# A change to a kernel

A Trainium2 kernel in raw Bass. Each change is traced through the code before it is run; then its result is given, and at the end why.

## The inputs

From the reference program:

~~~python
D_MODEL = 1024
BATCH = 1
SEQ = 1024
DEPTH = 2
N_META = 16
HEAD_DIM = 64
RWKV_HEADS = 8
RWKV_WIDTH = RWKV_HEADS * HEAD_DIM
DECAY_LORA = 64
ICLR_LORA = 64
GATE_LORA = 160
GN_EPS = 64e-5
MLA_HEADS = 8
QK_NOPE_DIM = 64
QK_ROPE_DIM = 32
V_HEAD_DIM = 64
Q_LORA_RANK = 256
KV_LORA_RANK = 256
ROPE_THETA = 10000.0
ATTN_BLOCK = 128
MLA_WIDTH = MLA_HEADS * V_HEAD_DIM
D_FF = 2816
CONV_WIDTH = 3
N_BRANCHES = 2
RWKV_COLS = 3 * RWKV_WIDTH + DECAY_LORA + ICLR_LORA + GATE_LORA
MLA_COLS = Q_LORA_RANK + KV_LORA_RANK + QK_ROPE_DIM
GATE_COLS = N_BRANCHES * D_MODEL
IN_COLS = RWKV_COLS + MLA_COLS + GATE_COLS
DEEPNORM_ALPHA = float((2 * DEPTH) ** 0.25)
DEEPNORM_BETA = float((8 * DEPTH) ** -0.25)
LN_EPS = 1e-5
RMS_EPS = 1e-6
kernel_name = "hybrid_rwkv7_mla_convffn_deepnorm"
~~~

The reference program's inputs, by name, type and shape:

~~~text
x: float32 [1, 1024, 1024]
meta_tokens: float32 [16, 1024]
ln_in_g: float32 [1024]
ln_in_b: float32 [1024]
w_in: float32 [2, 1024, 4416]
mu_shift: float32 [2, 1824]
w0: float32 [2, 512]
w_lora_up: float32 [2, 64, 512]
a0: float32 [2, 512]
a_lora_up: float32 [2, 64, 512]
g_lora_up: float32 [2, 160, 512]
k_k: float32 [2, 512]
k_a: float32 [2, 512]
r_k: float32 [2, 8, 64]
lnx_g: float32 [2, 512]
lnx_b: float32 [2, 512]
q_norm_g: float32 [2, 256]
w_uq: float32 [2, 256, 768]
kv_norm_g: float32 [2, 256]
w_uk: float32 [2, 256, 512]
w_uv: float32 [2, 256, 512]
w_proj_rwkv: float32 [2, 512, 1024]
w_proj_mla: float32 [2, 512, 1024]
w_out: float32 [2, 1024, 1024]
ln1_g: float32 [2, 1024]
ln1_b: float32 [2, 1024]
w_up: float32 [2, 1024, 5632]
conv_w: float32 [2, 3, 5632]
conv_b: float32 [2, 5632]
w_down: float32 [2, 2816, 1024]
ln2_g: float32 [2, 1024]
ln2_b: float32 [2, 1024]
~~~

## The kernel

This version passes the check below. Parts that the changes do not touch are left out, as marked.

~~~python
import itertools
import math
from contextlib import ExitStack
import concourse.bass as bass
from concourse import mybir
F32 = mybir.dt.float32
F32R = mybir.dt.float32r
ACT = mybir.ActivationFunctionType
ALU = mybir.AluOpType
AX = mybir.AxisListType
P = 128
DM = 1024
# ... lines 13 to 17 left out
NB = 3
NW = 348
TP = NB * NW
# ... lines 21 to 34 left out
RT = RW // P
# ... lines 36 to 59 left out
NBL = CH // SB
# ... lines 61 to 70 left out
    def __init__(self, sem, credit=0, step=1):
        self.sem, self.credit, self.step = sem, credit, step
    def of(self, n):
        return n * self.step + self.credit * self.step
# ... lines 75 to 78 left out
        self.sem, self.names, self.per, self.at = sem, list(names), len(names), 0
# ... lines 80 to 82 left out
    def did(self, ins, name):
        assert self.names[self.at] == name, (self.names[self.at], name)
        self.at = (self.at + 1) % self.per
        ins.then_inc(self.sem, 1)
    def of(self, i, name, back=0):
        value = i * self.per + (1 - back) * self.per + self.names.index(name) + 1
        assert not isinstance(value, int) or value > 0, (i, name, back)
        return value
class Phase:
# ... lines 92 to 95 left out
    def __enter__(self):
        self.stack = ExitStack()
        self.sems = [self.stack.enter_context(self.nc.semaphore(n, num=self.FIRST + i)) for i, n in enumerate(self.names)]
        self.block_cm = self.nc.Block()
        self.block = self.block_cm.__enter__()
# ... lines 101 to 107 left out
def build(nc, a, out):
    ds = bass.ds
    cursor = [0]
    def place(name, shape, dt, at):
        n = 4
        for s in shape[1:]:
            n *= s
        t = nc.alloc_sbuf_tensor_at(name, shape, dt, offset=at)
        cursor[0] = at + (n + 31) // 32 * 32
        return t
    def after(name, shape, dt=F32):
        return place(name, shape, dt, cursor[0])
    cursor[0] = 16512
# ... lines 121 to 123 left out
    w_at = cursor[0]
    w_raw = [after(f"w_raw{i}", [P, 1024]) for i in range(2)]
    w_hi, w_lo = [], []
    for i in range(2):
        w_hi.append(after(f"w_hi{i}", [P, 1024], F32R))
        w_lo.append(after(f"w_lo{i}", [P, 1024], F32R))
# ... lines 130 to 135 stand in the diff
    causal = after("causal", [CH, CH])
    consts = after("consts", [P, 5])
    vecs_of = [after(f"vecs{n}", [P, 255]) for n in range(DEPTH)]
    base = cursor[0]
    EPS_LN, EPS_RMS, EPS_GN, LN_SCALE = (consts[:, i:i + 1] for i in range(4))
    psum = nc.alloc_psum_tensor("psum", [P, 8, 512], F32)
    pset = [psum[:, 0:NB, 0:NW], psum[:, NB:2 * NB, 0:NW]]
# ... lines 143 to 159 left out
    def chunks3(ap):
        return ap.rearrange("p (b n) -> p b n", b=NB)
    def two(ap):
        return ap.rearrange("p (b n) -> p b n", b=2)
    def nrange(n):
        return slice(n * NW, (n + 1) * NW)
    def product(bank, kt, lhs_hi, lhs_lo, rhs_hi, rhs_lo, ready=None):
        last = None
        for k in range(kt):
# ... lines 169 to 171 left out
            for q, (w, x) in enumerate(passes):
                for n in range(NB):
                    last = nc.tensor.matmul(bank[:, n, :], w(k), x(k)[:, nrange(n)],
# ... lines 175 to 177 left out
    def two_products(his, los, high_ready, low_ready, sem):
        for k in range(KD):
            high_ready(k)
            for u in range(2):
                for q, half in enumerate((his, los)):
                    for n in range(NB):
                        nc.tensor.matmul(pset[u][:, n, :], wtile(half[u], KD)(k), h_hi[:, k, nrange(n)], start=(k == 0 and q == 0), stop=False)
            low_ready(k)
            for u in range(2):
                for n in range(NB):
                    last = nc.tensor.matmul(pset[u][:, n, :], wtile(his[u], KD)(k), h_lo[:, k, nrange(n)], start=False, stop=(k == KD - 1))
                if k == KD - 1:
                    sem(last, u)
    def keep_warm(bank, n):
        for _ in range(n):
            nc.tensor.matmul(psum[0:CH, bank, 0:4 * CH], ident[0:CH, 0:CH], pair_mask[:, :], start=True, stop=True)
    def product32(bank, pairs):
        last = None
        for k, (w, x) in enumerate(pairs):
            for n in range(NB):
                last = nc.tensor.matmul(bank[:, n, :], w, x[:, nrange(n)], start=(k == 0),
                                        stop=(k == len(pairs) - 1))
        return last
# ... lines 201 to 236 left out
    cursor[0] = base + 4 * (TP + 1) + 12
# ... lines 238 to 251 left out
    for n, v in enumerate((LN_EPS, RMS_EPS, GN_EPS, -0.5 * math.log(QK), 1.0)):
# ... lines 253 to 265 left out
    for g, chunks in enumerate(in_groups):
# ... lines 267 to 273 left out
    with Phase(nc, "const_loaded", "inv_loaded", "act_steps", "dve_steps", "pool_steps", "pe_tr", "pe_rows", "rows_loaded", "first0_in", "first1_in", "ident_in", "first_up", "diag_zero", "diag_in",
# ... lines 275 to 279 left out
        acts, dves, pools = Steps(act_s, act_names), Steps(dve_s, dve_names), Steps(pool_s, pool_names)
# ... lines 281 to 322 left out
        def _(dve):
            dves.give(dve)
            for n, v in enumerate((LN_EPS, RMS_EPS, GN_EPS, -0.5 * math.log(QK), 1.0)):
# ... lines 326 to 360 left out
        def _(act):
# ... lines 362 to 364 left out
            for dst, src in ((ones, a["c_ones"]), (head_ones, a["c_head"]), (pair_mask, a["c_pair"]),
# ... lines 366 to 381 left out
            for g, chunks in enumerate(in_groups):
# ... lines 383 to 397 left out
        def _(pool):
# ... lines 399 to 409 left out
            for g, chunks in enumerate(in_groups):
# ... lines 411 to 420 left out
        def _(pe):
# ... lines 422 to 426 left out
            def group(g, k):
# ... lines 428 to 431 left out
                for n, i in enumerate(in_groups[g]):
# ... lines 433 to 435 left out
            def first(n, k):
                pe.wait_ge(pools.sem, pools.of(0, f"lo{n}_{k}"))
                for u in range(2):
                    w_h, w_l_ = wtile(w_hi[u], KD)(k), wtile(w_lo[u], KD)(k)
                    for q, (w, x) in enumerate(((w_h, h_hi), (w_h, h_lo), (w_l_, h_hi))):
                        last = nc.tensor.matmul(pset[u][:, n, :], w, x[:, k, nrange(n)], start=(k == 0 and q == 0), stop=(k == KD - 1 and q == 2))
                if (n, k) == (NB - 1, KD - 1):
                    last.then_inc(first_up, 1)
            for n, i in enumerate(in_groups[0]):
# ... lines 445 to 465 left out
            def vectors():
                pe.wait_ge(const_loaded, 16 * 5)
                pe.wait_ge(rows_loaded, 16 * rows_n[0])
                for n in range(DEPTH):
                    pe.wait_ge(acts.sem, acts.of(0, f"aff{len(in_groups) - 1}_{KD - 2 + n}"))
                    for c, (i, m) in zip((0, 79, 167), enumerate((79, 88, 88))):
# ... lines 472 to 486 left out
    def layer(l):
        w_in_v = a["w_in"][l].rearrange("(k p) n -> p k n", p=P)
        vecs = vecs_of[l]
        cursor[0] = base
# ... lines 491 to 497 left out
        sq = [after(f"lat_sq{i}", [P, TP]) for i in range(2)]
# ... lines 499 to 513 left out
        copied = [n for n, (kind, _) in enumerate(tiles) if kind in ("qn", "kn")]
# ... lines 515 to 524 left out
        cursor[0] = qn_at
        for i, w in enumerate(up_w):
            up_lo.append(after(f"up_lo{i}", list(w.shape), F32R))
        for i, at in enumerate((w_at, gd0_at, gd0_at + 2048, w_at + 4096, gd0_at + 4096)):
# ... lines 529 to 532 left out
        cursor[0] = pair_at
# ... lines 534 to 544 left out
        cursor[0] = early_at
# ... lines 546 to 557 left out
        with Phase(nc, "raw0_loaded", "raw1_loaded", "hi_done", "split", "used", "act_steps", "dve_steps", "pe_tile",
# ... lines 559 to 638 left out
            def _(pool):
# ... lines 640 to 659 left out
                for e in range(2):
                    for x, (raw, hi) in enumerate(((k_raw0[e], k_hi0[e]), (q_raw0[e], q_hi0[e]))):
# ... lines 662 to 666 left out
            def _(pe):
# ... lines 668 to 671 left out
                def squares(t, n):
                    product32(pset[t % 2], [(ones[:, :], sq[i][:, :]) for i in range(2)]).then_inc(pe_tile, 1)
# ... lines 674 to 689 left out
                for n, (kind, i) in enumerate(tiles):
# ... lines 691 to 708 left out
                for c in range(NKB):
# ... lines 710 to 723 left out
                    for k in range(LT):
                        at, n = slice(c * BLK, c * BLK + rows_of(c)), rows_of(c)
                        hi, lo = lat_hi[1][:, k, at], lat_lo[:, LT + k, at]
                        for q, (x, w) in enumerate(((hi, up_hi), (hi, up_lo), (lo, up_hi))):
# ... lines 728 to 731 left out
            def _(act):
                acts.give(act)
                def latent_tile(n, u, t, slot):
                    act.wait_ge(used, u + 1)
                    if l and u < 2:
                        for dst, kind, name in ((latent[:, n, :], ACT.Copy, "cp"), (sq[slot][:, :], ACT.Square, "sq")):
# ... lines 738 to 743 left out
                    acts.did(nc.scalar.activation(chunks3(sq[slot][:, :]), pset[t % 2], ACT.Square), f"sq{n}")
# ... lines 745 to 763 left out
                acts.did(nc.scalar.activation(gd1[ROPE:ROPE + G1, 1:TP + 1].rearrange("p (b n) -> p b n", b=NB), pset[1][ROPE:ROPE + G1], ACT.Copy), "gd1")
                rms(6, 2, "k", 0.0)
                u_acts.give(act)
                for m, n in enumerate(copied):
# ... lines 768 to 830 left out
        cursor[0] = rwkv_base
# ... lines 832 to 836 left out
        cursor[0] = ident_at + 512
# ... lines 838 to 844 left out
        cursor[0] = raw1_at + 4 * row_bytes
# ... lines 846 to 881 left out
        def sums_at(n):
# ... lines 883 to 897 left out
        pe_n, act_n, dve_n, pool_n = [], [], [], []
        for n in range(-1, NS):
# ... lines 900 to 902 left out
            sums = sums_at(n) if n >= 0 else []
            s = n % PS if n >= 0 else None
            if n >= 0:
                pe_n += [f"S{n}_{e}" for e in range(2)]
                act_n += [f"exp{n}_{e}" for e in range(2)]
            pe_n += [f"R{r[0]}_{r[1]}_{r[2]}_{r[3]}" for r in rows] + [f"M{x}_{G}" for x, G in shifts] + [f"RS{x}_{G}" for x, G in sums]
            pe_n += [f"O{m}" for m in outputs_at(n)]
            act_n += [f"mc{x}_{G}_{e}" for x, G in shifts for e in range(2)]
            act_n += [f"rc{x}_{G}" for x, G in sums]
            if s in HALF_AT and g + 1 < RT:
                act_n += [f"hi{g + 1}_{HALF_AT[s][0]}{HALF_AT[s][1]}_{h}" for h in range(2)]
            for x, b, e, part in rows:
                dve_n += [max_names(x, b, e)[part]] + ([f"mx{x}_{b}_{e}"] if part else [])
            for x, G in sums:
                dve_n += [f"inv{x}_{G}", f"y{x}_{G}"]
            if n < 0:
                pool_n += [f"zero{p}" for p in range(1, 2)] + [f"one{e}" for e in range(2)]
            else:
                if s in LOW_AT and g + 1 < RT:
                    dve_n.append(f"lo{g + 1}_{LOW_AT[s][0]}{LOW_AT[s][1]}")
# ... lines 923 to 928 left out
        act_n.append("rc{}_{}".format(*last_group))
        dve_n += ["inv{}_{}".format(*last_group), "y{}_{}".format(*last_group)]
        with Phase(nc, "pe_steps", "act_steps", "dve_steps", "pool_steps", "qk00_in", "qk01_in", "qk10_in", "qk11_in", "v0_in", "v1_in", "y0_out",
                   "next_in", "next_hi", "next_lo", "pads", "next_tile") as (block, sm):
            pes, acts, dves, pools = Steps(sm[0], pe_n), Steps(sm[1], act_n), Steps(sm[2], dve_n), Steps(sm[3], pool_n)
            qk_in, v_in, y_out = (sm[4:6], sm[6:8]), sm[8:10], (sm[10], y_landed[l])
            next_in, next_hi, next_lo, pads, next_tile = sm[11:16]
# ... lines 936 to 938 left out
            row_no = {r: m for m, r in enumerate(row_order)}
# ... lines 940 to 943 left out
            for n in range(NS):
                ring += [("S", n, e) for e in range(2)] + [("M", *x) for x in shifts_at(n)] + [("RS", *x) for x in sums_at(n)]
            ring.append(("RS", *last_group))
            ring_no = {x: m for m, x in enumerate(ring)}
# ... lines 948 to 959 left out
            def _(sp):
# ... lines 961 to 983 left out
                for u in range(2):
                    sp.dma_start(kview(KD)(w_raw[u]), w_in_v[:, :, 3 * RW + u * P:3 * RW + (u + 1) * P]).then_inc(next_in, 16)
# ... lines 986 to 996 left out
            def _(pool):
# ... lines 998 to 1000 left out
                for e in range(2):
                    pools.did(nc.gpsimd.memset(k_hi[1][e][QK:QK + NSH, :].bitcast(F32), 1.0), f"one{e}")
# ... lines 1003 to 1025 left out
                for n in range(NS):
# ... lines 1027 to 1029 left out
                    if quarter_at(n):
                        u, q = quarter_at(n)
                        cols = slice(256 * q, 256 * q + 256)
                        pool.wait_ge(next_in, 32)
# ... lines 1034 to 1041 left out
            def _(pe):
# ... lines 1043 to 1117 left out
                for n in range(NS):
# ... lines 1119 to 1124 left out
                    for x in sums_at(n):
# ... lines 1126 to 1138 left out
            def _(act):
# ... lines 1140 to 1159 left out
                for n in range(NS):
# ... lines 1161 to 1165 left out
                    for x in sums_at(n):
# ... lines 1167 to 1177 left out
            def _(dve):
# ... lines 1179 to 1209 left out
                for n in range(NS):
# ... lines 1211 to 1213 left out
                    for x in sums_at(n):
# ... lines 1215 to 1218 left out
        cursor[0] = rwkv_base
        raw_p = [after(f"raw_p{i}", [P, TP + 1]) for i in range(2)]
        diff2 = after("diff2", [P, TP])
        mixed_p = [after(f"mixed_p{i}", [P, TP]) for i in range(2)]
        diff = [after(f"diff{i}", [P, TP]) for i in range(2)]
        mu = [after(f"mu{i}", [P, 1]) for i in range(2)]
        mix_end = cursor[0]
# ... lines 1226 to 1234 stand in the diff
        rate = after("rate", [P, TP])
        prep = after("prep", [P, NC, 4, CH])
        rkv = after("rkv", [P, 3, TP])
        w_l = after("w_l", [P, P])
        reset = after("reset", [P, T])
# ... lines 1240 to 1244 left out
        with Phase(nc, "raw0_loaded", "raw1_loaded", "hi_done", "split", "used", "act_pre", "dve_pre",
                   "act_steps", "dve_steps", "out0", "next_in",
# ... lines 1247 to 1252 left out
            next_in = sm[10]
# ... lines 1254 to 1259 left out
            def _(sp):
                def wsum_load(k):
# ... lines 1262 to 1264 left out
                    for q, (kb, mb) in enumerate(((0, 1), (0, 0), (1, 1), (1, 0))):
# ... lines 1266 to 1284 left out
                sp.dma_start(reset[:, :], a["c_reset"]).then_inc(next_in, 16)
                sp.wait_ge(outs[0].sem, outs[0].of(RT + 1))
                for n in (1, 0, 2):
                    sp.dma_start(rkv[:, n, :], rkv_d[n * RT]).then_inc(next_in, 16)
# ... lines 1289 to 1294 left out
                sp.wait_ge(next_in, 16 * 4)
# ... lines 1296 to 1319 left out
            def _(pe):
# ... lines 1321 to 1332 left out
                for s in range(2):
                    rows = slice(s * DECAY_LORA, P if s else DECAY_LORA)
                    pe.wait_ge(acts.sem, acts.of(nt // 2 - 1, f"raw{s}"))
                    product32(pset[s], [(w_l[rows, :], lora_x[rows, :])]).then_inc(lora_up, 1)
# ... lines 1337 to 1361 left out
            def _(dve):
# ... lines 1363 to 1370 left out
                for s, dst in enumerate((lora_x, gd0)):
# ... lines 1372 to 1384 left out
        cursor[0] = gate_end
        gst = [after(f"gst{i}", [P, TP]) for i in range(2)]
        rest_at = cursor[0]
        cursor[0] = rwkv_base
# ... lines 1389 to 1393 left out
        cursor[0] = rest_at
        mid = after("mid", [P, NC + 1])
        dsum = after("dsum", [P, NC])
        NP_ = 2 * NC
        adg = after("adg", [CH, NC, 2, CH])
        blk = after("blk", [NBL * NP_, SB, SB])
        ti = after("ti", [NBL * NP_, SB, SB])
        tit = after("tit", [NBL * NP_, SB, SB])
# ... lines 1402 to 1407 stand in the diff
        NGT = 4 * RT
        PQ = [slice(0, 4), slice(4, 8), slice(8, NC)]
        CUT = SB // 2
        def ct(t):
            return t[:, 0:T].rearrange("p (c n) -> p c n", n=CH)
# ... lines 1413 to 1418 stand in the diff
        for j in range(RT):
# ... lines 1420 to 1437 stand in the diff
            bonus_out, prep_out = Count(sm[8], 0, 16), Count(sm[9], 0, 16)
            gate_out = [Count(s, 0, 16) for s in (sm[10], gate_landed[l])]
            mid_pad = sm[11]
            k_in, next_in = sm[15:17]
            adg_out, blk_in, inv_out = Count(sm[12], 0, 16 * NBL), Count(sm[13], 0, 16), Count(sm[14], 0, 32 * NBL)
            @block.sync
            def _(sp):
# ... lines 1445 to 1453 left out
                def mixed(j):
                    if j:
                        sp.wait_ge(dves.sem, dves.of(0, f"bon{j - 1}"))
                    if j == RT - 1:
                        sp.wait_ge(rkv_landed[l], 16 * (3 * RT // 2 + 1))
                    sp.dma_start(rkv[:, 1, :], rkv_d[j + RT]).then_inc(k_in, 16)
                    for n in (0, 2):
                        sp.dma_start(rkv[:, n, :], rkv_d[j + n * RT]).then_inc(rkv_in, 16)
                def blocks_in(j):
                    if j:
                        sp.wait_ge(dves.sem, dves.of(0, f"I{j - 1}_t"))
                    sp.wait_ge(adg_out.sem, adg_out.of(j + 1))
                    sp.dma_start(blk[:, :, :], adg_d[j].rearrange("b u s i -> (b u) s i")).then_inc(blk_in.sem, 16)
                def pairs_out(j):
                    sp.wait_ge(acts.sem, acts.of(0, f"pa{j}_21"))
                    for b in range(NBL):
                        rows = slice(b * SB, (b + 1) * SB)
                        sp.dma_start(adg_d[j, b].rearrange("u s i -> s u i"), adg[rows, :, :, rows].rearrange("s c e i -> s (c e) i")).then_inc(adg_out.sem, 16)
                def inverses(j):
                    sp.wait_ge(dves.sem, dves.of(0, f"I{j}_t"))
                    for n, t in enumerate((ti, tit)):
                        for b in range(NBL):
                            sp.dma_start(inv_d[n, b, :, 2 * j:2 * j + 2].rearrange("c e i s -> c e (i s)"),
                                         t[b * NP_:(b + 1) * NP_, :, :].rearrange("u i s -> u (i s)")).then_inc(inv_out.sem, 16)
                for sem, n in ((w_got, 2), (raw_in[0].sem, 1), (k_in, 1), (reset_in, 1), (rkv_in, 2), (raw_in[1].sem, 1)):
# ... lines 1479 to 1499 left out
                for c in range(2):
                    sp.dma_start(pc[c][:, :, :], prep_d[c]).then_inc(next_in, 16)
                    sp.dma_start(vc[c][:, :, :], rkv_d[2 * RT:3 * RT, :, c * CH:(c + 1) * CH].rearrange("j p t -> p j t")).then_inc(next_in, 16)
                inverses(RT - 1)
                sp.wait_ge(inv_out.sem, inv_out.of(RT))
                sp.wait_ge(next_in, 16 * 4)
            @block.tensor
            def _(pe):
                pes.give(pe)
                def gate(u, bank, free):
# ... lines 1510 to 1512 left out
                    pes.did(product(bank, KD, wtile(g_hi[u % 3], KD), wtile(g_lo[u % 3], KD), hk(h_hi), hk(h_lo)), f"G{u}")
                def blocks(j, q):
                    if q == 0:
                        pe.wait_ge(dves.sem, dves.of(0, f"beta{j}"))
                    if q or j:
                        pe.wait_ge(acts.sem, acts.of(0, f"pa{j}_{q - 1}1" if q else f"pa{j - 1}_21"))
                    for n, c in enumerate(range(NC)[PQ[q]]):
# ... lines 1520 to 1523 left out
                for j in range(RT):
                    g = 3 * j
                    one, two = pset[j % 2], pset[1 - j % 2]
                    if j:
                        pe.wait_ge(w_got, j * 32 + 32)
                        pe.wait_ge(dves.sem, dves.of(0, f"bon{j - 1}"))
                        pes.did(product32(one, [(w_l[0:DECAY_LORA, :], lora_x[0:DECAY_LORA, :])]), f"zw{j}")
# ... lines 1531 to 1543 stand in the diff
                for u in range(3 * RT, NGT):
                    if u == 3 * RT:
                        free = (dves.sem, dves.of(0, f"bon{RT - 1}"))
                    else:
                        free = (acts.sem, acts.of(0, f"g{u - 2}"))
                    gate(u, pset[u % 2], free)
                pe.wait_ge(acts.sem, acts.of(0, f"pa{RT - 1}_21"))
                keep_warm(7, 2)
            @block.scalar
            def _(act):
# ... lines 1554 to 1559 left out
                def gate(u, bank):
# ... lines 1561 to 1563 left out
                    acts.did(nc.scalar.activation(chunks3(gst[u % 2][:, :]), bank, ACT.Sigmoid), f"g{u}")
                    act.wait_ge(acts.sem, acts.of(0, f"g{u}"))
                    act.dma_start(gate_d[u], gst[u % 2][:, :]).then_inc(gate_out[u % 2].sem, 16)
                def blocks(j, q):
                    act.wait_ge(pes.sem, pes.of(0, f"P{j}_{q}"))
                    if j and q == 0:
                        act.wait_ge(adg_out.sem, adg_out.of(j))
                    for e in range(2):
                        dst = adg[:, PQ[q], e, :]
                        acts.did(nc.scalar.activation(dst, psum[0:CH, 6 + e, 0:dst.shape[1] * CH].rearrange("p (u n) -> p u n", n=CH), ACT.Copy), f"pa{j}_{q}{e}")
                def square(j):
                    act.wait_ge(k_in, j * 16 + 16)
                    if j:
                        act.wait_ge(dves.sem, dves.of(0, f"beta{j - 1}"))
                    acts.did(nc.scalar.activation(sqn[:, :], rkv[:, 1, :], ACT.Square, scale=vcol(V_KK, j)), f"sq{j}")
                square(0)
                for j in range(RT):
                    g = 3 * j
                    one, two = pset[j % 2], pset[1 - j % 2]
                    if j:
                        act.wait_ge(pes.sem, pes.of(0, f"zw{j}"))
                    acts.did(nc.scalar.activation(chunks3(sw[:, :]), one, ACT.Sigmoid, bias=vcol(V_W0, j)), f"sw{j}")
                    if j:
                        act.wait_ge(pes.sem, pes.of(0, f"za{j}"))
                    acts.did(nc.scalar.activation(chunks3(rate[:, :]), two, ACT.Sigmoid, bias=vcol(V_A0, j)), f"a{j}")
                    act.wait_ge(dves.sem, dves.of(0, f"ssm{j}"))
                    acts.did(nc.scalar.activation(sqn[:, :], sqn[:, :], ACT.Ln), f"ln{j}")
                    act.wait_ge(acts.sem, acts.of(0, f"ln{j}"))
                    acts.did(nc.scalar.activation(sqn[:, :], sqn[:, :], ACT.Exp, scale=-0.5), f"rn{j}")
# ... lines 1593 to 1597 left out
                    act.wait_ge(dves.sem, dves.of(0, f"dsum{j}"))
                    acts.did(nc.scalar.activation(prep[:, :, 0, :], ct(sw), ACT.Exp, scale=-DECAY_C), f"eA{j}")
                    acts.did(nc.scalar.activation(prep[:, :, RHO, :], ct(cum), ACT.Exp, scale=-DECAY_C), f"eR{j}")
                    acts.did(nc.scalar.activation(prep[:, :, BETA, :], ct(cum), ACT.Exp, scale=DECAY_C), f"eB{j}")
                    acts.did(nc.scalar.activation(prep[:, :, KAPPA, :], ct(cum), ACT.Exp, scale=DECAY_C), f"eK{j}")
                    acts.did(nc.scalar.activation(decay[:, j, :], dsum[:, :], ACT.Exp, scale=-DECAY_C), f"eD{j}")
# ... lines 1604 to 1609 stand in the diff
                    gate(g + 1, one)
                    hi(g + 4)
                    blocks(j, 0)
                    blocks(j, 1)
                    act.wait_ge(dves.sem, dves.of(0, f"bon{j}"))
# ... lines 1615 to 1620 stand in the diff
                hi(g + 2)
                gate(g, pset[0])
                hi(g + 3)
                gate(g + 1, pset[1])
                gate(g + 2, pset[0])
                gate(g + 3, pset[1])
# ... lines 1627 to 1629 left out
            def _(dve):
                dves.give(dve)
                nc.vector.memset(mid[:, NC:NC + 1], 0.0).then_inc(mid_pad, 1)
                tt, stt, ts = nc.vector.tensor_tensor, nc.vector.scalar_tensor_tensor, nc.vector.tensor_scalar
                def mine(name):
                    dve.wait_ge(dves.sem, dves.of(0, name))
                def lo(u):
                    dve.wait_ge(acts.sem, acts.of(0, f"hi{u}"))
                    dves.did(tt(g_lo[u % 3][:, :], w_raw[u % 2][:, :], g_hi[u % 3][:, :], ALU.subtract), f"lo{u}")
                def solve_step(j, s):
# ... lines 1640 to 1642 left out
                    dves.did(tt(o, blk[:, s, s + 1:SB].unsqueeze(2).broadcast_to([NBL * NP_, n, w]),
                                ti[:, s, 0:w].unsqueeze(1).broadcast_to([NBL * NP_, n, w]), ALU.mult), f"I{j}_m{s}")
                    mine(f"I{j}_m{s}")
                    dves.did(tt(ti[:, s + 1:SB, 0:w], ti[:, s + 1:SB, 0:w], o, ALU.subtract), f"I{j}_s{s}")
                def solve_first(j):
                    if j:
                        dve.wait_ge(inv_out.sem, inv_out.of(j))
                    dves.did(nc.vector.memset(ti[:, :, :], 0.0), f"I{j}_z")
                    mine(f"I{j}_z")
                    dves.did(nc.vector.memset(cols_of(ti[:, :, :].rearrange("u i s -> u (i s)"), 0, SB + 1, SB, 1), 1.0), f"I{j}_d")
                    dve.wait_ge(blk_in.sem, blk_in.of(j + 1))
                    for s in range(CUT):
                        solve_step(j, s)
                def solve_rest(j):
                    for s in range(CUT, SB - 1):
# ... lines 1658 to 1663 stand in the diff
                    g = 3 * j
                    one, two = pset[j % 2], pset[1 - j % 2]
                    if j:
                        mine(f"beta{j - 1}")
                    dve.wait_ge(acts.sem, acts.of(0, f"sw{j}"))
                    dves.did(nc.vector.tensor_tensor_scan(cum[:, 0:T], reset[:, :], sw[:, 0:T], 0.0, ALU.mult, ALU.add), f"cum{j}")
                    mine(f"cum{j}")
                    dves.did(nc.vector.tensor_copy(mid[:, 0:NC], ct(cum)[:, :, MID]), f"mid{j}")
                    dve.wait_ge(pes.sem, pes.of(0, f"ss{j}"))
                    dves.did(ts(chunks3(sqn[:, :]), one, 1e-24, None, ALU.max), f"ssm{j}")
                    mine(f"mid{j}")
                    dves.did(tt(ct(cum), ct(cum), mid[:, 0:NC].unsqueeze(2).broadcast_to([P, NC, CH]), ALU.subtract), f"cen{j}")
                    mine(f"cen{j}")
                    dves.did(tt(sw[:, 0:T], cum[:, 0:T], sw[:, 0:T], ALU.subtract), f"cumx{j}")
                    dves.did(tt(dsum[:, :], ct(cum)[:, :, CH - 1], mid[:, 1:NC + 1], ALU.add), f"dsum{j}")
# ... lines 1679 to 1681 left out
                    dve.wait_ge(k_in, j * 16 + 16)
# ... lines 1683 to 1689 left out
                    dves.did(stt(rk[:, :], rkv[:, 0, :], vcol(V_RK, j), kp[:, :], ALU.mult, ALU.mult), f"rk{j}")
                    dve.wait_ge(acts.sem, acts.of(0, f"rn{j}"))
                    dves.did(stt(kk[:, :], rkv[:, 1, :], vcol(V_KK, j), sqn[:, :], ALU.mult, ALU.mult), f"kk{j}")
# ... lines 1693 to 1695 left out
                    dves.did(tt(rate[:, :], rate[:, :], kk[:, :], ALU.mult), f"b{j}")
                    dve.wait_ge(acts.sem, acts.of(0, f"eK{j}"))
                    dves.did(tt(prep[:, :, 0, :], prep[:, :, 0, :], ct(kk), ALU.mult), f"alpha{j}")
                    dves.did(tt(prep[:, :, KAPPA, :], prep[:, :, KAPPA, :], ct(kp), ALU.mult), f"kap{j}")
                    dves.did(tt(prep[:, :, RHO, :], prep[:, :, RHO, :], ct(rkv[:, 0, :]), ALU.mult), f"rho{j}")
# ... lines 1701 to 1706 stand in the diff
                    dve.wait_ge(pes.sem, pes.of(0, f"bn{j}"))
                    dves.did(tt(chunks3(bon[:, :]), two, chunks3(rkv[:, 2, :]), ALU.mult), f"bon{j}")
# ... lines 1709 to 1714 stand in the diff
                solve_rest(RT - 1)
        cursor[0] = rwkv_base
        cursor[0] = chunks_end
        tokc = [after(f"tokc{i}", [CH, RT, 3 * P]) for i in range(2)]
        am = [after(f"am{i}", [CH, HEADS, 4 * CH]) for i in range(3)]
# ... lines 1720 to 1723 left out
        cursor[0] = w_at
# ... lines 1725 to 1737 left out
        pe_n, act_n, dve_n = [], [], []
        for k in range(-2, NC):
# ... lines 1740 to 1745 left out
            act_n += only(s, "rhs#", "un#", "y#") + only(f, "tok#_0", "tok#_1", "tok#_2", "tok#_3")
            dve_n += only(n, "ym#_0") + only(f, "am#_0", "am#_1") + only(n, "x#", "xt#_0") + only(f, "am#_2", "am#_3") + only(s, "h#a0", "h#a1", "h#b0", "h#b1")
            dve_n += only(n, "ym#_1") + only(f, "am#_4", "am#_5") + only(n, "xt#_1") + only(f, "xe#", "am#_6", "am#_7", "xte#")
# ... lines 1749 to 1752 left out
        with Phase(nc, "pe_steps", "act_steps", "dve_steps", "chunk0_in", "chunk1_in", "chunk2_in", "inv0_in", "inv1_in", "zeros", "centre_done", "gate_high", "gate_low", "gate_moved") as (block, sm):
            centre_done, gate_high, gate_low, gate_moved = sm[9:13]
            pes, acts, dves = Steps(sm[0], pe_n), Steps(sm[1], act_n), Steps(sm[2], dve_n)
# ... lines 1756 to 1787 left out
            def _(pe):
                mm = nc.tensor.matmul
                pes.give(pe)
                def in_halves(bank, cols, lhs, rhs_, start=True, stop=True, shared=False):
                    for rows in (slice(0, HD), slice(HD, CH)):
                        last = mm(psum[rows, bank, cols], lhs[:, rows], rhs_, start=start, stop=stop, skip_group_check=shared)
# ... lines 1794 to 1948 left out
            def _(dve):
                tt = nc.vector.tensor_tensor
                dves.give(dve)
                nc.vector.scalar_tensor_tensor(centre[:, :], head_ones[:, :], -1.0 / HD, ident[:, :], ALU.mult, ALU.add).then_inc(centre_done, 1)
                def mine(name):
                    dve.wait_ge(dves.sem, dves.of(0, name))
                def masks(c, j):
# ... lines 1956 to 1959 left out
                    for h in (2 * j, 2 * j + 1):
                        dve.wait_ge(pes.sem, pes.of(0, f"A{c}_{h}"))
                        dves.did(tt(am[c % 3][:, h, :], psum[0:CH, B_AT + h % 2, 0:4 * CH], pair_mask[:, :], ALU.mult), f"am{c}_{h}")
                def half(t, first):
                    return cols_of(t[:, :, :], 0 if first else SB, SB2, 2, SB)
                def wide(bank, rows=CH):
                    return psum[0:rows, bank, 0:HEADS * SB2]
                def level_y0(c):
# ... lines 1968 to 1970 left out
                    dves.did(tt(half(ym0, True), wide(B_Y0).rearrange("p (h n w) -> p h n w", h=HEADS, n=2), level0, ALU.mult), f"ym{c}_0")
                def level_x0(c):
                    dve.wait_ge(pes.sem, pes.of(0, f"X{c}"))
                    t_ = half(x[c % 2], True)
                    dves.did(tt(t_, t_, wide(B_X).rearrange("p (h n w) -> p h n w", h=HEADS, n=2), ALU.subtract), f"x{c}")
                    dve.wait_ge(pes.sem, pes.of(0, f"XT{c}_0"))
                    t_ = half(xt[c % 2], False)
                    dves.did(tt(t_, t_, wide(B_XT).rearrange("p (h n w) -> p h n w", h=HEADS, n=2), ALU.subtract), f"xt{c}_0")
                def level_y1(c):
# ... lines 1980 to 1982 left out
                    dves.did(tt(ym1[:, :, :], wide(B_Y1).rearrange("p (h w) -> p h w", h=HEADS), level1, ALU.mult), f"ym{c}_1")
                def level_x1(c):
                    dve.wait_ge(pes.sem, pes.of(0, f"XT{c}_1"))
                    t_ = xt[c % 2][0:SB2, :, SB2:CH]
                    dves.did(tt(t_, t_, wide(B_XT, SB2).rearrange("p (h w) -> p h w", h=HEADS), ALU.subtract), f"xt{c}_1")
                def spread(c, m, dst):
                    src = xc[c % 2][:, m, :, :].unsqueeze(2).broadcast_to([CH, HEADS, NBL, SB])
                    dves.did(tt(dst[c % 2][:, :, :].rearrange("p h (b s) -> p h b s", b=NBL), src,
                                diag.rearrange("p (b s) -> p b s", b=NBL).unsqueeze(1).broadcast_to([CH, HEADS, NBL, SB]), ALU.mult), f"{('xe', 'xte')[m]}{c}")
                def state_update(c):
                    dve.wait_ge(pes.sem, pes.of(0, f"H{c}"))
                    new = psum[:, B_S0, :].rearrange("p (j d) -> p j d", j=RT)
                    for e in range(2):
                        rows, cols = slice(e * HD, (e + 1) * HD), slice(e * HD, (e + 1) * HD)
                        dves.did(tt(st_bd[rows, :, cols], st_bd[rows, :, cols], new[rows, :, cols], ALU.add), f"h{c}a{e}")
                    for e in range(2):
                        rows, cols = slice(e * HD, (e + 1) * HD), slice(e * HD, (e + 1) * HD)
                        mine(f"h{c}a{e}")
                        dves.did(tt(st_bd[rows, :, cols], st_bd[rows, :, cols], decay[rows, :, c:c + 1].broadcast_to([HD, RT, HD]), ALU.mult), f"h{c}b{e}")
# ... lines 2002 to 2032 left out
        cursor[0] = rwkv_base + (4 * RT * TP + 31) // 32 * 32
# ... lines 2034 to 2046 left out
        cursor[0] = max(cursor[0], gt_end)
# ... lines 2048 to 2056 left out
        cursor[0] = low_at
# ... lines 2058 to 2070 left out
        cursor[0] = low_row[2] + ROW
# ... lines 2072 to 2085 left out
        sum1, sum2, sum4 = (place(f"sum{n}", [P, WP], F32, w_at + 8192 + 2048 * i) for i, n in enumerate((1, 2, 4)))
# ... lines 2087 to 2141 left out
        cursor[0] = lsq_end
# ... lines 2143 to 2146 left out
        cursor[0] = lsq_end
# ... lines 2148 to 2151 left out
        class ShiftedNorm:
            def __init__(self, sems, more, g_col, b_col, mean_bank, var_bank):
                self.pe = Steps(sems[0], ["C0", "C1", "C2", "mean", "sums", "var"])
                self.act = Steps(sems[1], [f"cc{b}" for b in range(NB)] + [f"sq{k}" for k in range(KD)] + ["dd", "ln", "rs"] + [f"hi{k}" for k in range(KD)] + more)
# ... lines 2156 to 2166 left out
        def shift_pe(pe, n, b):
            n.pe.did(nc.tensor.matmul(psum[:, 6 + b % 2, 0:NW], ones[:, :], tot[:, nrange(b)], start=True, stop=True), f"C{b}")
        def shifted_pe(pe, n):
            for c in range(NB):
                last = nc.tensor.matmul(n.mean_bank[:, c, :], ones[:, :], acc[:, KD - 1, nrange(c)], start=False, stop=True)
            n.pe.did(last, "mean")
            pe.wait_ge(n.dve.sem, n.dve.of(0, f"q{KD - 2}"))
            for c in range(NB):
                last = nc.tensor.matmul(n.var_bank[:, c, :], ones[:, :], sq_sum[:, nrange(c)], start=True, stop=False)
            n.pe.did(last, "sums")
            pe.wait_ge(n.act.sem, n.act.of(0, f"sq{KD - 1}"))
            for c in range(NB):
                last = nc.tensor.matmul(n.var_bank[:, c, :], ones[:, :], sq_tmp[0][:, nrange(c)], start=False, stop=True)
            n.pe.did(last, "var")
            keep_warm(7, 10)
        def shifted_act(act, n):
            for b in range(NB):
                act.wait_ge(n.pe.sem, n.pe.of(0, f"C{b}"))
                n.act.did(nc.scalar.activation(c_mean[:, nrange(b)], psum[:, 6 + b % 2, 0:NW], ACT.Copy, scale=1.0 / (SHIFT * P)), f"cc{b}")
            for k in range(KD):
# ... lines 2187 to 2196 left out
                n.act.did(nc.scalar.activation(dst[:, :], d_last[:, :] if k == KD - 1 else acc[:, k, :], ACT.Square), f"sq{k}")
# ... lines 2198 to 2206 left out
        def deviate(dve, n, j):
            if j == 0:
                dve.wait_ge(n.act.sem, n.act.of(0, f"cc{NB - 1}"))
            n.dve.did(nc.vector.tensor_tensor(acc[:, j, :], acc[:, j, :], c_mean[:, :], ALU.subtract), f"d{j}")
        def square_sum(dve, n, j):
            dve.wait_ge(n.act.sem, n.act.of(0, f"sq{j}"))
# ... lines 2213 to 2251 left out
        def ones_half(bank, c, src, start, stop):
            n = QUARTER[c]
            for q in range(2):
                last = nc.tensor.matmul(psum[:, bank + q, 0:n], ones[:, :], src[:, q * n:(q + 1) * n], start=start, stop=stop)
# ... lines 2256 to 2365 left out
        def late_dve(dve, n, turned, u):
            tt, stt = nc.vector.tensor_tensor, nc.vector.scalar_tensor_tensor
            def mine(name):
                dve.wait_ge(n.dve.sem, n.dve.of(0, name))
            def summed_square(name, sq, before):
                dve.wait_ge(n.act.sem, n.act.of(0, sq))
                if before is not None:
                    mine(before)
                total_, one = (e_sqs, e_sqt) if name[0] == "e" else (sqs, sqt)
# ... lines 2375 to 2538 left out
        def tail_dve(dve, n, turned):
            tt, stt = nc.vector.tensor_tensor, nc.vector.scalar_tensor_tensor
# ... lines 2541 to 2594 left out
        act_n, dve_n = [], []
# ... lines 2596 to 2620 left out
        with Phase(nc, "m_raw0_loaded", "m_raw1_loaded", "m_hi_done", "m_split", "m_used", "o_steps", "n1_pe", "n1_act", "n1_dve",
# ... lines 2622 to 2635 left out
            next_in, next_hi, next_lo = sm[22:24], sm[24], sm[25]
# ... lines 2637 to 2688 left out
            def _(sp):
# ... lines 2690 to 2818 left out
                if l + 1 < DEPTH:
                    sp.wait_ge(pdn.sem, pdn.of(0, done_name(2, 1)))
                    for s in range(2):
                        sp.dma_start(kview(KD)(w_raw[s]), first_unit(l + 1, s)).then_inc(next_in[s], 16)
                    for s in range(2):
                        sp.wait_ge(next_lo, s + 1)
                        sp.dma_start(kview(KD)(w_raw[s]), first_unit(l + 1, 2 + s)).then_inc(next_in[s], 16)
                    sp.wait_ge(next_lo, 3)
                    for dst, src in mixed_unit(l + 1):
                        sp.dma_start(dst, src).then_inc(next_in[0], 16)
                    sp.wait_ge(next_in[0], 16 * 7)
                    sp.wait_ge(next_in[1], 16 * 2)
# ... lines 2831 to 2892 left out
            def _(pe):
# ... lines 2894 to 2967 left out
                def variance(j):
                    if j >= 2:
                        pe.wait_ge(ga.sem, ga.of(0, f"ln{j - 2}"))
                    pe.wait_ge(ga.sem, ga.of(0, f"sq{j}"))
                    gp.did(product32(pset[1 - j % 2], [(head_ones[:, :], grs[:, j, :])]), f"S{j}")
                def gate_chunks(q):
# ... lines 2974 to 2977 left out
                    for m in (2 * q, 2 * q + 1):
                        j, n = divmod(m, NB)
                        bank = psum[:, 6 + m % 2, 0:NW]
# ... lines 2981 to 3048 left out
            def _(act):
# ... lines 3050 to 3075 left out
                for j in range(RT):
                    act.wait_ge(gd.sem, gd.of(0, f"g{NB * j + NB - 1}"))
# ... lines 3078 to 3099 left out
                def taken(p, x_):
                    bank = pset["gv".index(x_)]
# ... lines 3102 to 3222 left out
                def next_high(s):
                    act.wait_ge(next_in[s], 16)
# ... lines 3225 to 3237 left out
                if l + 1 < DEPTH:
                    act.wait_ge(next_in[0], 32)
# ... lines 3240 to 3243 left out
            def _(dve):
# ... lines 3245 to 3252 left out
                one = lambda ap: ap.rearrange("p o t -> p (o t)")
# ... lines 3254 to 3344 left out
                for k in range(KD):
# ... lines 3346 to 3353 left out
                    if k == SHIFT:
                        dve.wait_ge(n1.pe.sem, n1.pe.of(0, f"C{NB - 1}"))
# ... lines 3356 to 3409 left out
                def weight_sum(p, n):
                    tt = nc.vector.tensor_tensor
# ... lines 3412 to 3430 left out
                def block_sum(p, name):
                    uv0, uv1, ug1 = (two(row(p, x_)[:, 2 + c * TD:2 + (c + 1) * TD]) for x_, c in (("uv", 0), ("uv", 1), ("ug", 1)))
                    bank, other, out, after_ = {"U2": (2, uv0, uv0, "P6"), "R5": (4, uv0, uv1, "P5"), "C22": (6, uv1, uv1, "P7"),
# ... lines 3434 to 3582 left out
~~~

## The check

Each version is built for the chip and then run in the instruction-level simulator with its race detector on. The run must end, and the outputs must be finite and agree with the reference within bounds. A version can fail by a data race, a semaphore race, a deadlock, NaN or inf, wrong values, a read of memory that it has not written, or a refusal by the build. The simulator fills memory that was never written with NaN and refuses most reads of bytes that still belong to an earlier tile. The race detector takes semaphore waits and drains, with what follows from them, as order. Queue order serves between TensorE's matmuls and transposes, except in the row-tile case below; on another engine it does not order a compute instruction's write after an earlier compute instruction's read, whatever the distance. It also counts as data races, when nothing orders them, two engines on one PSUM bank and 32-partition quadrant, reads included; two matmuls from different row tiles of one tiling mode into one bank and quadrant; and two Pool instructions in which different Q7 cores both read or both write the same 16 partitions, the cores being counted from each operand's start partition. A wait on an engine's compute instruction covers its earlier compute instructions. Most reads of SBUF or PSUM bytes last written under another tensor's name are refused, padding included.

## Change 1, to the kernel above

~~~diff
--- before.py
+++ after.py
@@ -130,6 +130,7 @@
     w_end = cursor[0]
     ident = after("ident", [P, P])
     ones = after("ones", [P, P])
+    HEAD_AT = cursor[0]
     head_ones = after("head_ones", [P, P])
     pair_mask = after("pair_mask", [CH, 4 * CH])
     level_mask = after("level_mask", [CH, (len(LEVELS) + 2) * CH])
@@ -1226,9 +1227,12 @@
         wsum = [place(f"wsum{i}", [P, 4, MF * P], F32, 229344 - (2 - i) * 16 * MF * P) for i in range(2)]
         cursor[0] = rwkv_base
         cum = after("cum", [P, TP])
+        SQN_AT = cursor[0]
         sqn = after("sqn", [P, TP])
+        KK_AT = cursor[0]
         kk = after("kk", [P, TP])
         kp = after("kp", [P, TP])
+        RK_AT = cursor[0]
         rk = after("rk", [P, TP])
         bon = rk
         sw = after("sw", [P, TP])
@@ -1402,6 +1406,12 @@
         outer = after("outer", [NBL * NP_, SB * SB // 4])
         g_hi = [*w_hi, after("w_hi2", [P, 1024], F32R)]
         g_lo = [*w_lo, after("w_lo2", [P, 1024], F32R)]
+        sums_at = cursor[0]
+        ones_hi = place("ones_hi", [P, TP], F32R, KK_AT)
+        head_r = place("head_r", [P, P], F32R, HEAD_AT)
+        sq_lo = place("sq_lo", [P, TP], F32R, SQN_AT)
+        rk_lo = place("rk_lo", [P, TP], F32R, RK_AT)
+        cursor[0] = sums_at
         assert cursor[0] <= 229344 - 4 * RT * NC, cursor[0]
         decay = place("decay", [P, RT, NC], F32, 229344 - 4 * RT * NC)
         RHO, BETA, KAPPA = 1, 2, 3
@@ -1413,6 +1423,11 @@
         def vcol(v, j):
             return vecs[:, v + j:v + j + 1]
         pe_n, act_n, dve_n = [], ["sq0"], []
+        def head_sums(bank, low_part):
+            for q, x in enumerate((ones_hi, low_part)):
+                for n in range(NB):
+                    last = nc.tensor.matmul(bank[:, n, :], head_r[:, :], x[:, nrange(n)], start=q == 0, stop=q == 1)
+            return last
         def solve_names(j, part):
             ends = [f"I{j}_{n}{i}" for i in (range(CUT) if part == 0 else range(CUT, SB - 1)) for n in "ms"]
             return [f"I{j}_z", f"I{j}_d"] + ends if part == 0 else ends + [f"I{j}_t"]
@@ -1420,18 +1435,19 @@
             g = 3 * j
             pe_n += ([f"zw{j}", f"za{j}"] if j else []) + [f"ss{j}", f"G{g}", f"G{g + 1}", f"P{j}_0", f"bn{j}", f"P{j}_1", f"G{g + 2}", f"P{j}_2"]
             act_n += [f"{n}{j}" for n in ("sw", "a", "ln", "rn")] + (["hi1"] if j == 0 else [])
-            act_n += [f"{n}{j}" for n in ("eA", "eR", "eB", "eK", "eD")] + [f"hi{g + 2}", f"g{g}", f"hi{g + 3}", f"g{g + 1}", f"hi{g + 4}"]
-            act_n += [f"pa{j}_00", f"pa{j}_01", f"pa{j}_10", f"pa{j}_11"] + ([f"sq{j + 1}"] if j + 1 < RT else []) + [f"g{g + 2}", f"pa{j}_20", f"pa{j}_21"]
+            act_n += [f"{n}{j}" for n in ("eA", "eR", "eB", "eK", "eD")] + [f"hi{g + 2}", f"g{g}", f"hi{g + 3}", f"rh{j}", f"g{g + 1}", f"hi{g + 4}"]
+            act_n += [f"pa{j}_00", f"pa{j}_01", f"pa{j}_10", f"pa{j}_11"] + ([f"sq{j + 1}", f"sh{j + 1}"] if j + 1 < RT else []) + [f"g{g + 2}", f"pa{j}_20", f"pa{j}_21"]
             dve_n += [f"{n}{j}" for n in ("cum", "mid", "ssm", "cen", "cumx", "dsum", "t", "kp", "rk", "kk")] + (["lo1"] if j == 0 else [])
             dve_n += [f"{n}{j}" for n in ("b", "alpha", "kap", "rho", "beta")]
-            dve_n += [f"lo{g + 2}", f"lo{g + 3}"] + (solve_names(j - 1, 0) if j else []) + [f"bon{j}", f"lo{g + 4}"] + (solve_names(j - 1, 1) if j else [])
+            dve_n += [f"lo{g + 2}", f"rl{j}", f"lo{g + 3}"] + (solve_names(j - 1, 0) if j else []) + [f"bon{j}", f"lo{g + 4}"] + (solve_names(j - 1, 1) if j else []) + ([f"sl{j + 1}"] if j + 1 < RT else [])
         g = 3 * RT
         pe_n += [f"G{u}" for u in range(g, NGT)]
         act_n += [f"hi{g + 2}", f"g{g}", f"hi{g + 3}", f"g{g + 1}", f"g{g + 2}", f"g{g + 3}"]
         dve_n += [f"lo{g + 2}"] + solve_names(RT - 1, 0) + [f"lo{g + 3}"] + solve_names(RT - 1, 1)
         with Phase(nc, "raw0_loaded", "raw1_loaded", "pe_steps", "act_steps", "dve_steps",
                    "rkv_in", "w_in", "reset_in", "bonus_out", "prep_out", "gate0_out", "mid_pad",
-                   "adg_out", "blk_in", "inv_out", "k_in", "next_in") as (block, sm):
+                   "adg_out", "blk_in", "inv_out", "k_in", "next_in", "head_rounded") as (block, sm):
+            head_rounded = sm[17]
             raw_in = [Count(s, 0, 16) for s in sm[0:2]]
             pes, acts, dves = Steps(sm[2], pe_n), Steps(sm[3], act_n), Steps(sm[4], dve_n)
             rkv_in, w_got, reset_in = sm[5:8]
@@ -1531,13 +1547,18 @@
                         pe.wait_ge(acts.sem, acts.of(0, f"g{g - 1}"))
                         pes.did(product32(two, [(w_l[DECAY_LORA:P, :], lora_x[DECAY_LORA:P, :])]), f"za{j}")
                     pe.wait_ge(acts.sem, acts.of(0, f"sw{j}"))
-                    pes.did(product32(one, [(head_ones[:, :], sqn[:, :])]), f"ss{j}")
+                    if j == 0:
+                        pe.wait_ge(head_rounded, 1)
+                        pes.did(product32(one, [(head_ones[:, :], sqn[:, :])]), f"ss{j}")
+                    else:
+                        pe.wait_ge(dves.sem, dves.of(0, f"sl{j}"))
+                        pes.did(head_sums(one, sq_lo), f"ss{j}")
                     gate(g, two, (acts.sem, acts.of(0, f"a{j}")))
                     gate(g + 1, one, (dves.sem, dves.of(0, f"ssm{j}")))
                     blocks(j, 0)
                     pe.wait_ge(acts.sem, acts.of(0, f"g{g}"))
-                    pe.wait_ge(dves.sem, dves.of(0, f"rk{j}"))
-                    pes.did(product32(two, [(head_ones[:, :], rk[:, :])]), f"bn{j}")
+                    pe.wait_ge(dves.sem, dves.of(0, f"rl{j}"))
+                    pes.did(head_sums(two, rk_lo), f"bn{j}")
                     blocks(j, 1)
                     gate(g + 2, one, (acts.sem, acts.of(0, f"g{g + 1}")))
                     blocks(j, 2)
@@ -1604,6 +1625,8 @@
                     hi(g + 2)
                     gate(g, two)
                     hi(g + 3)
+                    act.wait_ge(dves.sem, dves.of(0, f"alpha{j}"))
+                    acts.did(nc.scalar.activation(ones_hi[:, :], rk[:, :], ACT.Copy), f"rh{j}")
                     act.wait_ge(dves.sem, dves.of(0, f"beta{j}"))
                     act.dma_start(prep_d[:, :, j, :].rearrange("c p x -> p c x"),
                                   prep[:, :, :, :].rearrange("p c q n -> p c (q n)")).then_inc(prep_out.sem, 16)
@@ -1615,6 +1638,9 @@
                     act.dma_start(bonus_d[j], bon[:, :]).then_inc(bonus_out.sem, 16)
                     if j + 1 < RT:
                         square(j + 1)
+                        act.wait_ge(pes.sem, pes.of(0, f"bn{j}"))
+                        act.wait_ge(acts.sem, acts.of(0, f"sq{j + 1}"))
+                        acts.did(nc.scalar.activation(ones_hi[:, :], sqn[:, :], ACT.Copy), f"sh{j + 1}")
                     gate(g + 2, one)
                     blocks(j, 2)
                 g = 3 * RT
@@ -1658,6 +1684,7 @@
                         solve_step(j, s)
                     mine(f"I{j}_s{SB - 2}")
                     dves.did(nc.vector.tensor_copy(tit[:, :, :], ti[:, :, :].rearrange("u i s -> u s i")), f"I{j}_t")
+                nc.vector.tensor_copy(head_r[:, :], head_ones[:, :]).then_inc(head_rounded, 1)
                 dve.wait_ge(reset_in, 16)
                 dve.wait_ge(mid_pad, 1)
                 for j in range(RT):
@@ -1701,6 +1728,8 @@
                     mine(f"b{j}")
                     dves.did(tt(prep[:, :, BETA, :], prep[:, :, BETA, :], ct(rate), ALU.mult), f"beta{j}")
                     lo(g + 2)
+                    dve.wait_ge(acts.sem, acts.of(0, f"rh{j}"))
+                    dves.did(tt(rk_lo[:, :], rk[:, :], ones_hi[:, :], ALU.subtract), f"rl{j}")
                     lo(g + 3)
                     if j:
                         solve_first(j - 1)
@@ -1709,6 +1738,9 @@
                     lo(g + 4)
                     if j:
                         solve_rest(j - 1)
+                    if j + 1 < RT:
+                        dve.wait_ge(acts.sem, acts.of(0, f"sh{j + 1}"))
+                        dves.did(tt(sq_lo[:, :], sqn[:, :], ones_hi[:, :], ALU.subtract), f"sl{j + 1}")
                 lo(NGT - 2)
                 solve_first(RT - 1)
                 lo(NGT - 1)
~~~

### Trace

1. The hunks, in order.
   - `HEAD_AT` records the byte offset of `head_ones`.
   - `SQN_AT`, `KK_AT`, `RK_AT` record the offsets of `sqn`, `kk`, `rk`.
   - Four F32R tensors are placed on old bytes: `ones_hi` on `kk`, `head_r` on `head_ones`, `sq_lo` on `sqn`, `rk_lo` on `rk`. The cursor is saved in `sums_at` and restored.
   - `head_sums` is added: two passes of three F32R matmuls into a bank set.
   - The step lists gain `rh{j}`, `sh{j+1}` (ACT) and `rl{j}`, `sl{j+1}` (DVE). A semaphore `head_rounded`, `sm[17]`, is added.
   - PE: `ss0` keeps `product32` with `head_ones` after a wait on `head_rounded`. Later `ss{j}` and every `bn{j}` use `head_sums`.
   - ACT: `rh{j}` after `hi(g + 3)`, and `sh{j+1}` after `square(j + 1)`.
   - DVE: a copy of `head_ones` into `head_r` before the loop, `rl{j}` after `lo(g + 2)`, and `sl{j+1}` at the end of a trip.

2. Placement and names. `place` moves the cursor, but `cursor[0] = sums_at` puts it back, so the total does not grow. `head_r` is [P, P] in 4-byte elements, 512 bytes per partition, exactly `head_ones`. The other three are [P, TP], the shape of their hosts. The name `sums_at` was a function earlier in `layer`; its printed calls, such as `for x in sums_at(n)`, belong to the earlier attention phase, and `def sums_at(n)` is met again at the next `layer` call. It closes. The Phase list has 18 names, so index 17 is `head_rounded`.

3. Step order. In trip j, ACT issues `hi(g + 3)`, `rh{j}`, a DMA, `gate(g + 1, one)`, which is the order `hi{g + 3}`, `rh{j}`, `g{g + 1}`. After the bonus DMA come `square(j + 1)`, `sh{j+1}`, `gate(g + 2)`, again the list's order. DVE gives `lo(g + 2)`, `rl{j}`, `lo(g + 3)`, and `sl{j+1}` after `solve_rest(j - 1)`. For j = 3 (`RT` = 4) both lists drop `sh4` and `sl4`. The assertion in `did` holds.

4. Can the new waits make a cycle? In trip 0, `rh0` waits for `alpha0`, `rl0` for `rh0`, `bn0` for `rl0`, `bon0` for `bn0`. `alpha0` comes before `rl0` on DVE and needs neither `rh0` nor `bn0`. Then `sq1` needs `k_in` at 32, which SP raises after `bon0`; `sh1` needs `bn0` and `sq1`; `sl1` needs `sh1`; `ss1` needs `sl1`. DVE meets `ssm1` only after `sl1`. The middle trips j = 1, 2 repeat it with the solve steps between, which wait on DMAs and on DVE itself. Trip 3 ends without `sl4`. No cycle in the printed lines.

5. Is `ones_hi` over `kk` ordered?
   - `rh{j}` writes after `alpha{j}`. The wait covers the earlier DVE readers of `kk`, namely `b{j}` and `alpha{j}`.
   - `rl{j}` reads it after `rh{j}`, and PE reads it after `rl{j}`.
   - `sh{j+1}` overwrites it after `act.wait_ge(pes.sem, pes.of(0, f"bn{j}"))`, which includes `rl{j}` by transitivity.
   - `kk{j+1}` writes on DVE after the wait on `ss{j+1}` before `ssm{j+1}`. PE itself had waited for `sl{j+1}`. Thus both DVE's own read and PE's read are ordered.

   Each read follows a write under the name it uses. It closes.

6. Is `rk_lo` over `rk` ordered? `rl{j}` reads `rk` and writes the same element under `rk_lo`, after ACT's read (`rh{j}`). That wait also puts the earlier `rk{j}` write before it, through `alpha{j}`. PE reads `rk_lo` for `bn{j}`, and `bon{j}` writes all of `bon`, which is `rk` itself, after `bn{j}`. The DMA then reads `bon` under its own name. The guard for the next `rk` write against that DMA lies in lines left out and is not altered.

7. Is `sq_lo` over `sqn` ordered? `sq{j+1}` writes `sqn`, `sh{j+1}` reads it after its own-engine wait, and `sl{j+1}` replaces it after `sh{j+1}`. PE reads `sq_lo` after `sl{j+1}`. `ssm{j+1}` then writes all 1044 columns of `sqn` after `ss{j+1}`, so `ln{j+1}` reads bytes again owned by `sqn`. It closes by the full rewrite.

8. Operands and values. Both matmul operands of `head_sums` are F32R, and their writers are ACT and DVE instructions with F32R outputs. Rounded value plus rounded remainder, against a matrix whose use is a sum within each head, keeps the split accurate. Each bank column has one start at q = 0 and its stop at q = 1; n picks a separate bank. By the Trainium skill's PSUM page, the first matmul clears only that bank's bits, so three interleaved groups in three banks do not disturb each other.

9. Now `head_r` over `head_ones`. Under which name are these bytes owned after the copy? The writer is `nc.vector.tensor_copy(head_r[:, :], head_ones[:, :]).then_inc(head_rounded, 1)`. In layer 0 its input was loaded as `head_ones`, so the copy's own read is accounted for. After it, all 512 bytes of each partition were last written as `head_r`.

10. What reads `head_ones` afterwards? Trip 0 of PE is first: `pe.wait_ge(head_rounded, 1)` and then `product32(one, [(head_ones[:, :], sqn[:, :])])`. The wait does order the read after the copy, so no race exists. But that order also fixes the ownership: on every schedule the stationary operand is read as `head_ones` when its bytes were last written as `head_r`. The stored numbers may be the same; the check refuses the read by name. Unlike `sqn` and `rk`, `head_ones` is not rewritten under its own name: its load `(head_ones, a["c_head"])` belongs to the setup phase.

11. Remaining places. The same mismatch follows in layer 0 in `centre` (`head_ones[:, :], -1.0 / HD`), in `variance(j)` with `(head_ones[:, :], grs[:, j, :])`, and in layer 1 in the copy itself. None is reached before `ss0`. Reads of `head_r` in `ss1` and `bn0` are owned correctly, and are ordered after the copy through DVE's later steps.

12. Weighing. The order of the three reused work buffers holds, the counts match and no cycle appears. The certain fault is `ss0` in the first layer: the wait forces the read of `head_ones` after the write of `head_r`. The forecast is a refused read of bytes holding another tensor's data, before any output can be compared.

Verdict before the run: it reads memory that it has not written, or goes out of bounds (chance of passing: 5 in 100).

### Result

The version read memory that it had not written, or went out of bounds.

~~~text
RuntimeError: Attempt to read data for sbuf tensor head_ones_59 (id: 16) accessed memory that's potentially conflicting with
  - head_r_5316 (line 115, 
~~~

## Why change 1 failed

Another version passed the same check. Against the failing version:

~~~diff
--- before.py
+++ after.py
@@ -130,7 +130,6 @@
     w_end = cursor[0]
     ident = after("ident", [P, P])
     ones = after("ones", [P, P])
-    HEAD_AT = cursor[0]
     head_ones = after("head_ones", [P, P])
     pair_mask = after("pair_mask", [CH, 4 * CH])
     level_mask = after("level_mask", [CH, (len(LEVELS) + 2) * CH])
@@ -1406,9 +1405,9 @@
         outer = after("outer", [NBL * NP_, SB * SB // 4])
         g_hi = [*w_hi, after("w_hi2", [P, 1024], F32R)]
         g_lo = [*w_lo, after("w_lo2", [P, 1024], F32R)]
+        head_r = after("head_r", [P, P], F32R)
         sums_at = cursor[0]
         ones_hi = place("ones_hi", [P, TP], F32R, KK_AT)
-        head_r = place("head_r", [P, P], F32R, HEAD_AT)
         sq_lo = place("sq_lo", [P, TP], F32R, SQN_AT)
         rk_lo = place("rk_lo", [P, TP], F32R, RK_AT)
         cursor[0] = sums_at
~~~

`head_r = place("head_r", [P, P], F32R, HEAD_AT)` puts a second tensor on the 512 bytes per partition of `head_ones`. The DVE line `nc.vector.tensor_copy(head_r[:, :], head_ones[:, :]).then_inc(head_rounded, 1)` then writes those bytes under the name `head_r`, and nothing printed rewrites them as `head_ones`. The deciding rule is the check's: most reads of SBUF or PSUM bytes last written under another tensor's name are refused. The message names both tensors, a read of `head_ones` conflicting with `head_r`, but not the reading instruction.

The first such read is likely `product32(one, [(head_ones[:, :], sqn[:, :])])` for `ss0`, since `pe.wait_ge(head_rounded, 1)` forces it after the copy. In the kernel before the change the same read was safe because no other tensor lay on those bytes.

The repair drops `HEAD_AT` and gives `head_r` its own space with `after`, ahead of `sums_at = cursor[0]`, so the restored cursor keeps it. That removes the overlap, a cure rather than a silencing.

On a chip (not run), the wait orders the read, and the bytes would hold the rounded matrix. Whether its entries are exact in F32R depends on `c_head`, which is not printed; 0/1 entries would likely survive unchanged.

The trace in hindsight. Steps 9 and 10 decided it: the copy takes the bytes over as `head_r`, and the wait on `head_rounded` makes the `ss0` read come after it on every schedule.

The passing version keeps the placements of `ones_hi`, `sq_lo` and `rk_lo`, the step lists and the waits, so the result supports steps 3 to 8 in the simulator. Step 6 left the guard of `rk` against the bonus DMA to lines left out; the passing version settles that for the check. Step 8's claim that the rounded matrix suits a head sum rested on unprinted `c_head` values; the passing version agrees with the reference. Step 11's later readers, `centre` and `variance(j)`, are also freed by the repair.

To carry over. When a new tensor is placed on the bytes of a constant, list every later read of the constant under its old name, other phases and the next layer included; a semaphore wait orders such a read but does not give the bytes back to the old name.
